# A change to a kernel

A Trainium2 kernel in Tile for eight cores. Each change is traced through the code before it is run; then its result is given, and at the end why.

## The inputs

From the reference program:

~~~python
D_MODEL = 2048
BATCH = 1
SEQ = 256
DEPTH = 1
GRID_W = 64
CTX_LEN = 256
EPS = 1e-6
N_MOD = 6
DN_HEADS = 8
DN_DK = 128
DN_DV = 128
DN_CONV = 5
DN_CHUNK = 64
MLA_HEADS = 8
MLA_Q_RANK = 512
MLA_KV_RANK = 256
MLA_NOPE = 128
MLA_ROPE = 64
MLA_V = 128
MLA_SCALE = (MLA_NOPE + MLA_ROPE) ** -0.5
Q_BLOCK = 128
ROPE_BASE = 10000.0
FN_GROUPS = 4
FN_GROUP_W = 256
N_BRANCH = 3
BRANCH_W = DN_HEADS * DN_DV
FF_HIDDEN = ((8 * D_MODEL + 3 * 256 - 1) // (3 * 256)) * 256
DN_QKV_W = DN_HEADS * (2 * DN_DK + DN_DV)
DN_Z_W = DN_HEADS * DN_DV
FN_W = FN_GROUPS * FN_GROUP_W
IN_SPLITS = (DN_QKV_W, DN_Z_W, 2 * DN_HEADS, 2 * DN_HEADS, MLA_Q_RANK, MLA_KV_RANK, MLA_ROPE, FN_W, N_BRANCH * D_MODEL)
N_IN = sum(IN_SPLITS)
kernel_name = "hybrid_dit_deltanet_fnet_mla"
_drawn_inputs = setup_float32
def setup_float32(seed: int = 0) -> dict:
    key = jax.random.key(0)
    ks = jax.random.split(key, 20)
    f32 = jnp.float32
    nrm = lambda k, shape, scale: jax.random.normal(k, shape, f32) * scale
    dt = jnp.exp(jax.random.uniform(ks[10], (DEPTH, 2, DN_HEADS), f32, minval=math.log(1e-3), maxval=math.log(1e-1)))
    return {
        "x": nrm(ks[0], (BATCH, SEQ, D_MODEL), 1.0),
        "c": nrm(ks[1], (BATCH, D_MODEL), 1.0),
        "ctx": nrm(ks[2], (BATCH, CTX_LEN, D_MODEL), 1.0),
        "c_ctx": nrm(ks[3], (D_MODEL,), 1.0),
        "w_ada": nrm(ks[4], (DEPTH, D_MODEL, N_MOD * D_MODEL), 0.5 * D_MODEL ** -0.5),
        "b_ada": nrm(ks[5], (DEPTH, N_MOD * D_MODEL), 0.02),
        "norm_g": 1.0 + nrm(ks[6], (DEPTH, 4, D_MODEL), 0.05),
        "w_in": nrm(ks[7], (DEPTH, D_MODEL, N_IN), D_MODEL ** -0.5),
        "dn_conv": nrm(ks[8], (DEPTH, DN_CONV, DN_QKV_W), DN_CONV ** -0.5),
        "dn_a_log": jnp.log(jax.random.uniform(ks[9], (DEPTH, 2, DN_HEADS), f32, minval=1.0, maxval=16.0)),
        "dn_dt_bias": dt + jnp.log(-jnp.expm1(-dt)),
        "dn_norm_g": 1.0 + nrm(ks[11], (DEPTH, DN_DV), 0.05),
        "mla_q_norm_g": 1.0 + nrm(ks[12], (DEPTH, MLA_Q_RANK), 0.05),
        "mla_kv_norm_g": 1.0 + nrm(ks[13], (DEPTH, MLA_KV_RANK), 0.05),
        "w_uq": nrm(ks[14], (DEPTH, MLA_Q_RANK, MLA_HEADS * (MLA_NOPE + MLA_ROPE)), MLA_Q_RANK ** -0.5),
        "w_ukv": nrm(ks[15], (DEPTH, MLA_KV_RANK, MLA_HEADS * (MLA_NOPE + MLA_V)), MLA_KV_RANK ** -0.5),
        "w_branch": nrm(ks[16], (DEPTH, N_BRANCH, BRANCH_W, D_MODEL), BRANCH_W ** -0.5),
        "w_out": nrm(ks[17], (DEPTH, D_MODEL, D_MODEL), D_MODEL ** -0.5),
        "w_ffn_in": nrm(ks[18], (DEPTH, D_MODEL, 2 * FF_HIDDEN), D_MODEL ** -0.5),
        "w_ffn_out": nrm(ks[19], (DEPTH, FF_HIDDEN, D_MODEL), FF_HIDDEN ** -0.5),
    }
def setup_float32(seed=0):
    import zlib
    import numpy as np
    out = dict(_drawn_inputs(seed))
    spreads = {}
    factors = {'dn_norm_g': 5.722, 'mla_q_norm_g': 8.0, 'mla_kv_norm_g': 8.0}
    for name, (base, spread) in spreads.items():
        noise = np.random.default_rng([zlib.crc32(name.encode()), seed]).standard_normal(out[name].shape)
        drawn = base * np.exp(spread * noise) if base else spread * noise
        out[name] = __import__('jax').numpy.asarray(drawn.astype(out[name].dtype))
    for name, factor in factors.items():
        out[name] = (out[name] * factor).astype(out[name].dtype)
    return out
def setup_inputs():
    return {k: jnp.asarray(v).astype(jnp.bfloat16) for k, v in setup_float32(0).items()}
~~~

## The kernel

This version passes the check below. Parts that the changes do not touch are left out, as marked.

~~~python
import math
import ml_dtypes
import numpy as np
import concourse.bass as bass
from concourse import mybir
BF = mybir.dt.bfloat16
F32 = mybir.dt.float32
AF = mybir.ActivationFunctionType
ALU = mybir.AluOpType
GRP = [list(range(8))]
EPS = 1e-6
NEG = -30000.0
MS = 108
def input_shard_spec():
    return {}
def _consts():
    i = np.arange(128)
    J, I = i[:, None], i[None, :]
    ident = np.eye(128)
    ones = np.ones((128, 128))
    tri = [(J <= I) * 1.0, (J >= I) * 1.0]
    mstrict = [np.where(J < I, 0.0, NEG), np.where(J > I, 0.0, NEG)]
# ... lines 23 to 26 left out
        same = (J // (2 * s)) == (I // (2 * s))
# ... lines 28 to 37 left out
        blk, off = k // 16, k % 16
        if blk in (0, 2):
# ... lines 40 to 57 left out
    C, S = np.cos(w) / 16.0, np.sin(w) / 16.0
# ... lines 59 to 87 left out
def kernel(tc, ins, outs):
# ... lines 89 to 93 left out
    NC = allc.shape[1]
    NEARLY = 256
    pid = nc.sync.partition_id()
    pida = nc.scalar.partition_id()
    V, A, T = nc.vector, nc.scalar, nc.tensor
    with tc.sbuf_pool(name="wp", bufs=1) as wp, tc.sbuf_pool(name="sb", bufs=1) as sb, \
            tc.psum_pool(name="ps", bufs=3) as pp, \
            tc.manual_schedule(engines={mybir.EngineType.SP}):
        def psD(shape, dt=F32, name="pd"):
            return pp.tile(shape, dt, name=name, tag="d", bufs=3)
        def psM(shape, dt=F32, name="pm"):
            return pp.tile(shape, dt, name=name, tag="m", bufs=2)
        def psF(shape, dt=F32, name="pf"):
            return pp.tile(shape, dt, name=name, tag="f", bufs=2)
        def st(shape, dt=BF, name="t", tag=None, bufs=1):
            return sb.tile(shape, dt, name=name, tag=tag or name, bufs=bufs)
        OVB, OVC, OVD, OVE = 52608, 68992, 93568, 109952
        def ov(shape, name, off, dt=BF):
            return wp.tile(shape, dt, name=name, offset=off)
        def acts(name):
            return tc.keep_in_program_order(A.preload_act_table_set(name)).ins
        LNEXP, SILU = "natural_log_exp_and_others", "silu_and_others"
        A.preload_act_table_set(LNEXP)
        wuq = ov([MS, 6, 256], "wuq", 142720)
        wkv = st([MS, 3, 256], name="wkv")
        gqk = st([MS, 9], name="gqk")
# ... lines 120 to 128 left out
        const = st([128, NC], name="const")
        def cst(n, a=0, b=None):
            o, w = off[n]
            return const[:, o + a:o + (w if b is None else b)]
        xc = st([128, 4, 256], name="xc")
        A.dma_start(out=cstg[0:16, :], in_=ins["c"][0].rearrange("(k f) -> k f", f=128))
        A.dma_start(out=cstg[16:32, :], in_=ins["c_ctx"].rearrange("(k f) -> k f", f=128))
        A.dma_start(out=const[:, 0:NEARLY], in_=c_dram[:, 0:NEARLY])
# ... lines 137 to 145 left out
        A.dma_start(out=stage[123:124, :], in_=ins["dn_norm_g"][:, :])
        ada01 = [ov([128, 16, 256], f"ada{s}", OVB + 8192 * s) for s in range(2)]
        def ada_src(s, k0, k1):
            return ins["w_ada"][0][k0 * 128:k1 * 128, bass.ds(pid * 256 + s * 2048, 256)].rearrange("(k p) c -> p k c", p=128)
        for s in range(2):
            for k0 in (0, 8):
                nc.sync.dma_start(out=ada01[s][:, k0:k0 + 8, :], in_=ada_src(s, k0, k0 + 8))
        win = ins["w_in"][0]
        def gate(dst, src):
            V.tensor_copy(dst, src)
        def wload(name, c0, n, o, ksplit=1, after=None):
            w = ov([128, 16, n], name, o)
            if after is not None:
                gate(w[0:1, 0:1, 0:2], after)
            kk = 16 // ksplit
            for q in range(ksplit):
                nc.sync.dma_start(out=w[:, q * kk:(q + 1) * kk, :],
                                  in_=win[q * kk * 128:(q + 1) * kk * 128, bass.ds(c0, n)].rearrange("(k p) c -> p k c", p=128))
            return w
        w_misc = wload("w_misc", 4096 + pid * MS, MS, 0)
        w_k = wload("w_k", pid * 128 + 1024, 128, 7552)
# ... lines 167 to 170 left out
        lqs = st([128, 1], F32, name="lqs")
# ... lines 172 to 174 left out
        one = st([128, 1], F32, name="one")
        V.memset(one[:], 1.0)
        ident, ones = cst("ident"), cst("ones")
        def rsqrt(out, in_, n, tmp, bias=None):
            A.activation(tmp, in_, AF.Ln, bias=epst[0:tmp.shape[0], :], scale=1.0 / n)
            A.activation(out, tmp, AF.Exp, bias=zero[0:tmp.shape[0], :] if bias is None else bias[0:tmp.shape[0], :], scale=-0.5)
        def sigm(out, in_, tmp):
            A.activation(tmp, in_, AF.Exp, scale=-1.0)
            A.activation(tmp, tmp, AF.Ln, bias=one[0:tmp.shape[0], :])
            A.activation(out, tmp, AF.Exp, scale=-1.0)
        def allgather(dst, src, pat="R p f -> S p R f"):
            with tc.collective(replica_groups=GRP, shared_outs=[dst], sems=1) as cc:
                n = cc.remote_dma_broadcast_einops(dst, src, remote_sem=cc.sems[0], repeat=pat)
                cc.wait_inc(cc.sems[0], n, acquire=[dst])
        cnt = [0]
        def evac(out, in_):
            cnt[0] += 1
            if cnt[0] % 2:
                A.copy(out, in_)
            else:
                V.tensor_copy(out, in_)
        ss = st([128, 4], F32, name="ss")
        for i in range(4):
            junk = st([128, 256], name="junk", tag="junk", bufs=2)
            V.scalar_tensor_tensor(junk[:], in0=xc[:, i, :], scalar=1.0, in1=xc[:, i, :], op0=ALU.mult, op1=ALU.mult, accum_out=ss[:, i:i + 1])
        ssa = st([128, 8, 4], F32, name="ssa")
        hTt = [ov([128, 8, 512], f"hT{t}", OVD + 8192 * t) for t in range(2)]
        misc = ov([MS, 8, 512], "misc", OVE)
        cps = psM([128, 32], BF, name="cps")
        T.transpose(cps[:], cstg[:], ident[0:32, 0:32])
# ... lines 205 to 211 left out
        vec = st([128, 128], F32, name="vec")
        def vecs(a, b):
            vps = psM([128, 128], BF, name="vps")
            T.transpose(vps[:], stage[:], ident)
            V.tensor_copy(vec[:, a:b], vps[:, a:b])
        vecs(32, 128)
        scv = sc[:].rearrange("p (a k) -> p k a", a=2)
        mps = psM([128, 2, 2, 2], name="mps")
        for s in range(2):
            for t in range(2):
                for k in range(16):
                    T.matmul(mps[:, s, t, :], lhsT=ada01[s][:, k, t * 128:(t + 1) * 128], rhs=scv[:, k, :], start=k == 0, stop=k == 15)
        bv = vec[:, 96:108].rearrange("p (t s) -> p s t", t=2)
        gv = vec[:, 32:40].rearrange("p (t n) -> p n t", t=2)
        smod = st([128, 2, 2], F32, name="smod")
        amod = st([128, 2, 2], F32, name="amod")
        ex = lambda ap: ap.unsqueeze(2).to_broadcast([128, 2, 2])
        V.tensor_tensor(smod[:], mps[:, 0], ex(bv[:, 0]), op=ALU.add)
        V.tensor_tensor(amod[:], mps[:, 1], ex(bv[:, 1]), op=ALU.add)
        V.scalar_tensor_tensor(amod[:], in0=amod[:], scalar=1.0, in1=ex(gv[:, 0]), op0=ALU.add, op1=ALU.mult)
        hsrc = ov([128, 2, 512], "hsrc", OVC + 20480)
        xsn = ov([128, 4, 256], "xsn", OVC + 22528)
        KO = [2 * r + t for t in range(2) for r in range(8)]
        def hT(k, a, b):
            return hTt[k % 2][:, k // 2, a:b]
        def proj(ps, w, a=0, b=512):
            for n, k in enumerate(KO):
                T.matmul(ps, lhsT=w[:, k, :], rhs=hT(k, a, b), start=n == 0, stop=n == 15)
        misc_s = st([MS, 512], name="misc_s")
        with tc.collective(replica_groups=GRP, shared_outs=[ssa[:], hTt[0][:], hTt[1][:], misc[:]], sems=4) as cc:
            ccx = [cc]
            def bcast(i, dst, src, cc=None):
                cc = cc or ccx[0]
                n = cc.remote_dma_broadcast_einops(dst, src, remote_sem=cc.sems[i], repeat="R p f -> S p R f")
                cc.wait_inc(cc.sems[i], n, acquire=[dst])
            bcast(0, ssa[:], ss[:])
            sst = st([128, 4], F32, name="sst")
            V.tensor_reduce(sst[:], ssa[:].rearrange("p r f -> p f r"), axis=mybir.AxisListType.X, op=ALU.add)
            r0 = st([128, 4], F32, name="r0")
            r0t = st([128, 4], F32, name="r0t")
            rsqrt(r0[:], sst[:], 2048, r0t[:])
            for i in range(4):
                V.tensor_scalar(xsn[:, i, :], xc[:, i, :], r0[:, i:i + 1], None, op0=ALU.mult)
            for t in range(2):
                tp = psD([128, 4, 128], BF, name="tp")
                for i in range(4):
                    T.transpose(tp[:, i, :], xsn[:, i, t * 128:(t + 1) * 128], ident)
                A.activation(hsrc[:, t, 0:256], tp[:, 0:2, :].rearrange("p i f -> p (i f)"), AF.Identity, bias=smod[:, t, 1:2], scale=amod[:, t, 1:2])
                V.tensor_scalar(hsrc[:, t, 256:512], tp[:, 2:4, :].rearrange("p i f -> p (i f)"), amod[:, t, 0:1], smod[:, t, 0:1], op0=ALU.mult, op1=ALU.add)
                bcast(1 + t, hTt[t][:], hsrc[:, t, :])
            w_q = wload("w_q", pid * 128, 128, 3456, after=hsrc[0:1, 1:2, 300:302])
            w_v = wload("w_v", pid * 128 + 2048, 128, 11648)
            mp = psM([MS, 512], name="mp")
            proj(mp[:], w_misc)
            last_act = A.copy(misc_s[:], mp[:])
            bcast(3, misc[:], misc_s[:])
        g2 = misc[0:1, 0:1, 0:2]
        gate(const[0:1, NEARLY:NEARLY + 2], misc[0:1, 0, 0:2])
        nc.sync.dma_start(out=const[:, NEARLY:], in_=c_dram[:, NEARLY:])
        selba = st([32, 4], name="selba")
# ... lines 272 to 298 left out
        ada25 = []
        def ada_load(s):
            t_ = ov([128, 16, 256], f"ada{s + 2}", OVB + 8192 * (s % 2))
            nc.sync.dma_start(out=t_[:, 0:8, :], in_=ada_src(s + 2, 0, 8))
            nc.sync.dma_start(out=t_[:, 8:16, :], in_=ada_src(s + 2, 8, 16))
            ada25.append(t_)
        ada_load(0)
        ada_load(1)
        w_g = [wload(f"w_g{b}", pid * 256 + 5984 + b * 2048, 256, 28032 + 8192 * b, ksplit=2) for b in range(3)]
        def m2(s0, m2p):
            for s in (s0, s0 + 1):
                for t in range(2):
                    for k in range(16):
                        T.matmul(m2p[:, s - s0, t:t + 1], lhsT=ada25[s][:, k, t * 128:(t + 1) * 128], rhs=scv[:, k, 0:1], start=k == 0, stop=k == 15)
            V.tensor_tensor(m2s[:, s0:s0 + 2, :], m2p[:], bv[:, 2 + s0:4 + s0, :], op=ALU.add)
        m2s = st([128, 4, 2], F32, name="m2s")
        act = {}
        nrm = {}
        def qkv(j, w):
            qp = psM([128, 512], name="qp")
            proj(qp[:], w)
            acc = ov([128, 2, 256], f"acc{j}", 134528 + 2048 * (j % 2), F32)
            pv = qp[:].rearrange("p (a t) -> p a t", a=2)
            cw = lambda tap: vec[:, 108 + 5 * j + tap:109 + 5 * j + tap]
            A.activation(acc[:], pv, AF.Copy, scale=cw(2))
            for tap in (1, 3, 0, 4):
                sft = tap - 2
                lo, hi = max(0, -sft), 256 - max(0, sft)
                V.scalar_tensor_tensor(acc[:, :, lo:hi], in0=pv[:, :, lo + sft:hi + sft], scalar=cw(tap), in1=acc[:, :, lo:hi], op0=ALU.mult, op1=ALU.add)
            sg_ = ov([128, 512], f"sg_{j}", 138624, F32)
            av = acc[:].rearrange("p a t -> p (a t)")
            sigm(sg_[:], av, sg_[:])
            a_ = st([128, 512], name=f"act{j}")
            V.tensor_tensor(a_[:], av, sg_[:], op=ALU.mult)
            act[j] = a_
            if j < 2:
                sq = st([128, 512], name="sq", tag="sq", bufs=2)
                V.tensor_tensor(sq[:], a_[:], a_[:], op=ALU.mult)
                sp_ = psD([128, 512], name="sp_")
                T.matmul(sp_[:], lhsT=ones, rhs=sq[:], start=True, stop=True)
                rn = ov([128, 512], f"rn{j}", 140672, F32)
                rsqrt(rn[:], sp_[:], 1.0, rn[:], bias=lqs if j == 0 else None)
                n_ = st([128, 512], name=f"nrm{j}")
                V.tensor_tensor(n_[:], a_[:], rn[:], op=ALU.mult)
                nrm[j] = n_
        def totok(src, dst):
            tp = psD([128, 4, 128], BF, name="tp2")
            for c in range(4):
                T.transpose(tp[:, c, :], src[:, c * 128:(c + 1) * 128], ident)
            evac(dst[:], tp[:])
        ktok = ov([128, 4, 128], "ktok", 118144)
        vtok = ov([128, 4, 128], "vtok", 119168)
        qkv(1, w_k)
        kT = nrm[1]
        bps = psD([128, 4, 4], name="bps")
        for c in range(4):
            T.matmul(bps[:, c, :], lhsT=misc[0:32, 0, c * 128:(c + 1) * 128], rhs=selba[:], start=True, stop=True)
        y8 = st([128, 4, 4], F32, name="y8")
        V.tensor_scalar(y8[:, :, 0:2], bps[:, :, 0:2], -1.0, None, op0=ALU.mult)
        V.tensor_tensor(y8[:, :, 2:4], bps[:, :, 2:4], dtb[:].unsqueeze(1).to_broadcast([128, 4, 2]), op=ALU.add)
        ab = st([128, 4, 4], F32, name="ab")
        A.activation(ab[:], y8[:], AF.Abs)
        A.activation(ab[:], ab[:], AF.Exp, scale=-1.0)
        A.activation(ab[:], ab[:], AF.Ln, bias=one[:])
        sp8 = st([128, 4, 4], F32, name="sp8")
        V.scalar_tensor_tensor(sp8[:], in0=y8[:], scalar=0.0, in1=ab[:], op0=ALU.max, op1=ALU.add)
        ea = st([128, 2], F32, name="ea")
        A.activation(ea[:], alog[:], AF.Exp)
        gbf = st([128, 4, 2], name="gbf")
        V.scalar_tensor_tensor(gbf[:], in0=sp8[:, :, 2:4], scalar=-1.0, in1=ea[:].unsqueeze(1).to_broadcast([128, 4, 2]), op0=ALU.mult, op1=ALU.mult)
        lnb = st([128, 4, 2], name="lnb")
        V.tensor_scalar(lnb[:], sp8[:, :, 0:2], -1.0, None, op0=ALU.mult)
# ... lines 371 to 382 left out
        kdec = st([128, 4, 2], F32, name="kdec")
        V.tensor_tensor(kdec[:], gps[:, 1], ngc[:], op=ALU.add)
        A.activation(kdec[:], kdec[:], AF.Exp)
        egl = st([128, 4, 2], F32, name="egl")
        A.activation(egl[:], gps[:, 1], AF.Exp)
        AT = ov([128, 2, 4, 128], "AT", OVC + 6144)
        gk = psD([128, 4, 128], name="gk")
        for c in range(4):
            kc = kT[:, c * 128:(c + 1) * 128]
            T.matmul(gk[:, c, :], lhsT=kc, rhs=kc, start=True, stop=True)
        for d in range(2):
            rb = psD([128, 4, 128], name="rb")
            tri = cst("tri", d * 128, d * 128 + 128)
            msk = cst("ms", d * 128, d * 128 + 128)
            for c in range(4):
                T.matmul(rb[:, c, :], lhsT=gbf[:, c, d:d + 1].to_broadcast([128, 128]), rhs=tri, start=True, stop=False)
                T.matmul(rb[:, c, :], lhsT=lnb[:, c, d:d + 1].to_broadcast([128, 128]), rhs=ident, start=False, stop=False)
                T.matmul(rb[:, c, :], lhsT=ident, rhs=msk, start=False, stop=True)
            e1 = st([128, 4, 128], name="e1", tag="kA", bufs=4)
            for c in range(4):
                A.activation(e1[:, c, :], rb[:, c, :], AF.Exp, bias=ngc[:, c, d:d + 1])
            V.tensor_tensor(AT[:, d], gk[:], e1[:], op=ALU.mult)
        totok(kT, ktok)
        qkv(0, w_q)
        qkv(2, w_v)
        qT, vT = nrm[0], act[2]
        totok(vT, vtok)
        lvm0 = cst("lev0").rearrange("p (d i) -> p d i", d=2)
        lvm = cst("lev").rearrange("p (l d i) -> p l d i", l=6, d=2)
        b0 = ov([128, 2, 4, 128], "BT0", OVC + 10240)
        V.tensor_tensor(b0[:], AT[:], lvm0.unsqueeze(2).to_broadcast([128, 2, 4, 128]), op=ALU.mult)
        TT = ov([128, 2, 4, 128], "TT", OVC + 12288)
        idb = ident.unsqueeze(1).unsqueeze(1).to_broadcast([128, 2, 4, 128])
        V.tensor_tensor(TT[:], idb, b0[:], op=ALU.subtract)
        Tm = ov([128, 2, 4, 128], "Tm", OVC + 14336)
        for d in range(2):
# ... lines 419 to 421 left out
            A.copy(Tm[:, d], tp[:])
        def cols(ap, s, par):
            return ap.rearrange("p c (n two s) -> p (c n) two s", two=2, s=s)[:, :, par, :]
        def cols1(ap, s, par):
            return ap.rearrange("p (n two s) -> p n two s", two=2, s=s)[:, :, par, :]
        for l in range(1, 7):
# ... lines 428 to 455 left out
        for dst, src, scl in ((Kb, ktok, bege), (Vb, vtok, beta), (Kd, ktok, kdec)):
            V.tensor_tensor(dst[:], src[:].unsqueeze(2).to_broadcast([128, 4, 2, 128]), scl[:].unsqueeze(3).to_broadcast([128, 4, 2, 128]), op=ALU.mult)
        QKT = ov([128, 2, 2, 128], "QKT", 120192)
# ... lines 459 to 486 left out
        opt = pp.tile([128, 2, 128], F32, name="opt", tag="o", bufs=1)
# ... lines 488 to 491 left out
        S = [None, None]
# ... lines 493 to 520 left out
        m2(0, psF([128, 2, 2], name="m2p"))
# ... lines 522 to 545 left out
        for c in range(2):
            V.scalar_tensor_tensor(ydn[:, c * 128:(c + 1) * 128], in0=ops[c], scalar=vec[:, 123:124], in1=rz[:, c * 128:(c + 1) * 128], op0=ALU.mult, op1=ALU.mult)
        yfm = st([128, 2, 256], name="yfm")
        wq_r = wuq[:]
        for r in range(6):
            V.tensor_scalar(wuq[:, r, 0:192], wuq[:, r, 0:192], gqk[:, r:r + 1], None, op0=ALU.mult)
        for r in range(3):
            V.tensor_scalar(wkv[:, r, :], wkv[:, r, :], gqk[:, 6 + r:7 + r], None, op0=ALU.mult)
        for blk in range(4):
            sblk, sgn = (blk + 1, -1.0) if blk in (0, 2) else (blk - 1, 1.0)
            V.tensor_scalar(wuq[:, :, 192 + blk * 16:208 + blk * 16], wuq[:, :, 128 + sblk * 16:144 + sblk * 16], sgn, None, op0=ALU.mult)
        sqq = ov([MS, 6, 256], "sqq", 0)
        sqk = ov([MS, 3, 512], "sqk", 3072)
        V.tensor_tensor(sqq[:], misc[:, 0:6, 256:512], misc[:, 0:6, 256:512], op=ALU.mult)
        V.tensor_tensor(sqk[:], misc[:, 5:8, :], misc[:, 5:8, :], op=ALU.mult)
        rqp = psM([128, 256], name="rqp")
        for r in range(6):
            T.matmul(rqp[:], lhsT=cst("mq", r, r + 1)[0:MS].to_broadcast([MS, 128]), rhs=sqq[:, r, :], start=r == 0, stop=r == 5)
        rql = ov([128, 256], "rql", 10240, F32)
        rq = ov([128, 256], "rq", 11264, F32)
        rsqrt(rq[:], rqp[:], 512, rql[:], bias=lsc)
        rkp = psM([128, 512], name="rkp")
        for r in range(3):
# ... lines 569 to 632 left out
        U = st([128, 2, 256], name="U")
# ... lines 634 to 652 left out
        with tc.collective(replica_groups=GRP, shared_outs=[yfm_a[:], ydn_a[:]], sems=2) as cc:
# ... lines 654 to 657 left out
        for b in range(3):
            gp = psF([128, 2, 256], name="gp")
            for ct in range(2):
                for n, k in enumerate(KO):
                    T.matmul(gp[:, ct, :], lhsT=w_g[b][:, k, ct * 128:(ct + 1) * 128], rhs=hT(k, 256, 512), start=n == 0, stop=n == 15)
            evac(tg[:, b], gp[:])
        m2(2, psF([128, 2, 2], name="m2q"))
        fmv = st([128, 4, 2], F32, name="fmv")
        V.tensor_tensor(fmv[:, 0, :], m2s[:, 0, :], gv[:, 1], op=ALU.mult)
        V.tensor_copy(fmv[:, 1, :], m2s[:, 1, :])
        V.scalar_tensor_tensor(fmv[:, 2, :], in0=m2s[:, 2, :], scalar=1.0, in1=gv[:, 2], op0=ALU.add, op1=ALU.mult)
        V.tensor_tensor(fmv[:, 3, :], m2s[:, 3, :], gv[:, 3], op=ALU.mult)
        idf = ov([128, 128], "idf", OVC + 21504, F32)
        V.tensor_copy(idf[:], ident)
        onf = ov([128, 128], "onf", OVC + 22016, F32)
        V.tensor_copy(onf[:], ones)
        rows = st([128, 4, 256], F32, name="rows")
        for q2 in range(2):
            rwp = psF([128, 2, 256], name="rwp")
            for q in range(2):
                for t in range(2):
                    dg = ov([128, 128], f"dg{q2}{q}{t}", OVC + 22528 + 512 * t, F32)
                    V.tensor_scalar(dg[:], idf[:], fmv[:, 2 * q2 + q, t:t + 1], None, op0=ALU.mult)
                    T.matmul(rwp[:, q, t * 128:(t + 1) * 128], lhsT=onf[:], rhs=dg[:], start=True, stop=True)
            evac(rows[:, 2 * q2:2 * q2 + 2, :], rwp[:])
        gm1r, s3r, a3r, gm5r = (rows[:, q, :] for q in range(4))
        acts(SILU)
        tc.keep_in_program_order(A.activation(tg[:], tg[:], AF.Tanh, scale=0.5))
        acts(LNEXP)
        V.tensor_scalar(tg[:], tg[:], 0.5, 0.5, op0=ALU.mult, op1=ALU.add)
        wfi = []
        for q in range(8):
# ... lines 690 to 706 left out
        for b in (1, 2, 0):
            for ct in range(2):
# ... lines 709 to 714 left out
                if b == 1:
                    acc2[ct] = mm_
                elif b == 2:
                    V.tensor_tensor(acc2[ct][:], acc2[ct][:], mm_[:], op=ALU.add)
                else:
                    last_mo = V.tensor_tensor(mo[ct][:], acc2[ct][:], mm_[:], op=ALU.add)
                    bcast(ct, m_a[ct][:], mo[ct][:])
        Y = [psM([128, 256], name=f"Y{tt}") for tt in range(2)]
        for ct in range(2):
            for tt in range(2):
                for r in range(8):
                    T.matmul(Y[tt][:], lhsT=m_a[ct][:, r, tt * 128:(tt + 1) * 128], rhs=wo[:, 2 * r + ct, :], start=ct + r == 0, stop=ct + r == 8)
        stt = st([128, 2, 3], F32, name="stt")
        yg, ya, xa = [], [], []
        for tt in range(2):
            xo = xc[:, 2 + tt, :]
            xa_ = st([128, 256], F32, name="xa", tag="xa", bufs=2)
            V.tensor_tensor(xa_[:], xo, a3r, op=ALU.mult)
            xa.append(xa_)
        for tt in range(2):
            xo = xc[:, 2 + tt, :]
            junk = st([128, 256], name="junk", tag="junk", bufs=2)
            A.activation(junk[:], Y[tt][:], AF.Square, accum_out=stt[:, tt, 0:1])
            yg_ = ov([128, 256], f"yg{tt}", OVE + 1024 * tt, F32)
            V.tensor_tensor(yg_[:], Y[tt][:], gm1r, op=ALU.mult)
            junk2 = st([128, 256], name="junk", tag="junk", bufs=2)
            V.scalar_tensor_tensor(junk2[:], in0=yg_[:], scalar=1.0, in1=xo, op0=ALU.mult, op1=ALU.mult, accum_out=stt[:, tt, 1:2])
            junk3 = st([128, 256], name="junk", tag="junk", bufs=2)
            A.activation(junk3[:], yg_[:], AF.Square, accum_out=stt[:, tt, 2:3])
            yg.append(yg_)
        bcast(2, sta[:], stt[:].rearrange("p a b -> p (a b)"))
        for tt in range(2):
            ya_ = ov([128, 256], f"ya{tt}", OVE + 4096 + 1024 * tt, F32)
            V.tensor_tensor(ya_[:], yg[tt][:], a3r, op=ALU.mult)
            ya.append(ya_)
        SS = st([128, 2, 3], F32, name="SS")
        V.tensor_reduce(SS[:].rearrange("p a b -> p (a b)"), sta[:].rearrange("p r f -> p f r"), axis=mybir.AxisListType.X, op=ALU.add)
# ... lines 752 to 766 left out
        for tt in range(2):
# ... lines 768 to 770 left out
        for ct in range(2):
            tp = psF([128, 2, 128], BF, name="tph")
            for tt in range(2):
                T.transpose(tp[:, tt, :], h2[:, tt, ct * 128:(ct + 1) * 128], ident)
            if ct:
                A.copy(h2s[:, ct, :], tp[:].rearrange("p a b -> p (a b)"))
            else:
                V.tensor_copy(h2s[:, ct, :], tp[:].rearrange("p a b -> p (a b)"))
            bcast(3 + ct, h2a[ct][:], h2s[:, ct, :])
        cc5.__exit__(None, None, None)
        for tt in range(2):
            x1_ = ov([128, 256], f"x1_{tt}", OVE + 6144 + 1024 * tt, F32)
            V.scalar_tensor_tensor(x1_[:], in0=yg[tt][:], scalar=r1[:, tt:tt + 1], in1=xc[:, 2 + tt, :], op0=ALU.mult, op1=ALU.add)
            x1.append(x1_)
        wmx = ov([128, 16, 128], "wmx", 142720)
        with tc.issue_after(last_mo.ins):
            for q in range(8):
                V.tensor_copy(wmx[:, 2 * q:2 * q + 2, :].rearrange("p k (g c) -> p k g c", g=2), wfi[q][:, :, :, 640:704])
# ... lines 789 to 822 left out
        Y2 = [psM([128, 256], name=f"Z{tt}") for tt in range(2)]
        def ffo(tt, js, start, stop):
            for j in js:
                kp = 64 if j == 5 else 128
                for r in range(8):
                    T.matmul(Y2[tt][:], lhsT=hid_a[j][0:kp, r, tt * 128:(tt + 1) * 128], rhs=wfo[0:kp, r, j, :],
                             start=start and j == js[0] and r == 0, stop=stop and j == js[-1] and r == 7)
        with tc.manual_schedule(engines={mybir.EngineType.PE}):
            ffo(0, (5, 0, 1, 2, 3, 4), True, True)
            ffo(1, (5, 0, 1, 2, 3, 4), True, True)
        s5a = [st([128, 8, 1], F32, name=f"s5a{tt}") for tt in range(2)]
        fin = [ov([128, 8, 256], f"fin{tt}", OVB + 4096 * tt) for tt in range(2)]
        with tc.collective(replica_groups=GRP, shared_outs=[s5a[0][:], fin[0][:], s5a[1][:], fin[1][:]], sems=4) as cc:
            ccx[0] = cc
            for tt in range(2):
                s5 = st([128, 1], F32, name="s5", tag="s5", bufs=2)
                junk = st([128, 256], name="junk", tag="junk", bufs=2)
                A.activation(junk[:], Y2[tt][:], AF.Square, accum_out=s5[:])
                bcast(2 * tt, s5a[tt][:], s5[:])
                yg_ = ov([128, 256], f"yh{tt}", OVE + 2048 + 1024 * tt, F32)
# ... lines 843 to 852 left out
~~~

## The check

Each version is built for the chip and then run in the instruction-level simulator with its race detector on. The run must end, and the outputs must be finite and agree with the reference within bounds. A version can fail by a data race, a semaphore race, a deadlock, NaN or inf, wrong values, a read of memory that it has not written, or a refusal by the build. The simulator fills memory that was never written with NaN and refuses most reads of bytes that still belong to an earlier tile. Tile gives a tile its slot at its first write; tiles of one tag take their slots in the order in which the code first writes them, while other ready work may be reordered; a deadlock over slots is found when the kernel is built.

## Change 1, to the kernel above

~~~diff
--- before.py
+++ after.py
@@ -95,7 +95,8 @@
     NEARLY = 256
     pid = nc.sync.partition_id()
     pida = nc.scalar.partition_id()
-    V, A, T = nc.vector, nc.scalar, nc.tensor
+    V, A, T, G = nc.vector, nc.scalar, nc.tensor, nc.gpsimd
+    DVE = mybir.EngineType.DVE
     with tc.sbuf_pool(name="wp", bufs=1) as wp, tc.sbuf_pool(name="sb", bufs=1) as sb, \
             tc.psum_pool(name="ps", bufs=3) as pp, \
             tc.manual_schedule(engines={mybir.EngineType.SP}):
@@ -152,7 +153,7 @@
                 nc.sync.dma_start(out=ada01[s][:, k0:k0 + 8, :], in_=ada_src(s, k0, k0 + 8))
         win = ins["w_in"][0]
         def gate(dst, src):
-            V.tensor_copy(dst, src)
+            G.tensor_copy(dst, src)
         def wload(name, c0, n, o, ksplit=1, after=None):
             w = ov([128, 16, n], name, o)
             if after is not None:
@@ -193,6 +194,8 @@
                 A.copy(out, in_)
             else:
                 V.tensor_copy(out, in_)
+        start_order = tc.manual_schedule(engines={DVE})
+        start_order.__enter__()
         ss = st([128, 4], F32, name="ss")
         for i in range(4):
             junk = st([128, 256], name="junk", tag="junk", bufs=2)
@@ -216,19 +219,6 @@
             V.tensor_copy(vec[:, a:b], vps[:, a:b])
         vecs(32, 128)
         scv = sc[:].rearrange("p (a k) -> p k a", a=2)
-        mps = psM([128, 2, 2, 2], name="mps")
-        for s in range(2):
-            for t in range(2):
-                for k in range(16):
-                    T.matmul(mps[:, s, t, :], lhsT=ada01[s][:, k, t * 128:(t + 1) * 128], rhs=scv[:, k, :], start=k == 0, stop=k == 15)
-        bv = vec[:, 96:108].rearrange("p (t s) -> p s t", t=2)
-        gv = vec[:, 32:40].rearrange("p (t n) -> p n t", t=2)
-        smod = st([128, 2, 2], F32, name="smod")
-        amod = st([128, 2, 2], F32, name="amod")
-        ex = lambda ap: ap.unsqueeze(2).to_broadcast([128, 2, 2])
-        V.tensor_tensor(smod[:], mps[:, 0], ex(bv[:, 0]), op=ALU.add)
-        V.tensor_tensor(amod[:], mps[:, 1], ex(bv[:, 1]), op=ALU.add)
-        V.scalar_tensor_tensor(amod[:], in0=amod[:], scalar=1.0, in1=ex(gv[:, 0]), op0=ALU.add, op1=ALU.mult)
         hsrc = ov([128, 2, 512], "hsrc", OVC + 20480)
         xsn = ov([128, 4, 256], "xsn", OVC + 22528)
         KO = [2 * r + t for t in range(2) for r in range(8)]
@@ -252,17 +242,39 @@
             rsqrt(r0[:], sst[:], 2048, r0t[:])
             for i in range(4):
                 V.tensor_scalar(xsn[:, i, :], xc[:, i, :], r0[:, i:i + 1], None, op0=ALU.mult)
+            tps = []
             for t in range(2):
                 tp = psD([128, 4, 128], BF, name="tp")
                 for i in range(4):
                     T.transpose(tp[:, i, :], xsn[:, i, t * 128:(t + 1) * 128], ident)
+                tps.append(tp)
+            mps = psM([128, 2, 2, 2], name="mps")
+            for s in range(2):
+                for t in range(2):
+                    for k in range(16):
+                        T.matmul(mps[:, s, t, :], lhsT=ada01[s][:, k, t * 128:(t + 1) * 128], rhs=scv[:, k, :], start=k == 0, stop=k == 15)
+            bv = vec[:, 96:108].rearrange("p (t s) -> p s t", t=2)
+            gv = vec[:, 32:40].rearrange("p (t n) -> p n t", t=2)
+            smod = st([128, 2, 2], F32, name="smod")
+            amod = st([128, 2, 2], F32, name="amod")
+            ex = lambda ap: ap.unsqueeze(2).to_broadcast([128, 2, 2])
+            V.tensor_tensor(smod[:], mps[:, 0], ex(bv[:, 0]), op=ALU.add)
+            V.tensor_tensor(amod[:], mps[:, 1], ex(bv[:, 1]), op=ALU.add)
+            V.scalar_tensor_tensor(amod[:], in0=amod[:], scalar=1.0, in1=ex(gv[:, 0]), op0=ALU.add, op1=ALU.mult)
+            for t in range(2):
+                tp = tps[t]
                 A.activation(hsrc[:, t, 0:256], tp[:, 0:2, :].rearrange("p i f -> p (i f)"), AF.Identity, bias=smod[:, t, 1:2], scale=amod[:, t, 1:2])
                 V.tensor_scalar(hsrc[:, t, 256:512], tp[:, 2:4, :].rearrange("p i f -> p (i f)"), amod[:, t, 0:1], smod[:, t, 0:1], op0=ALU.mult, op1=ALU.add)
                 bcast(1 + t, hTt[t][:], hsrc[:, t, :])
+            start_order.__exit__(None, None, None)
             w_q = wload("w_q", pid * 128, 128, 3456, after=hsrc[0:1, 1:2, 300:302])
             w_v = wload("w_v", pid * 128 + 2048, 128, 11648)
             mp = psM([MS, 512], name="mp")
-            proj(mp[:], w_misc)
+            kp = psM([128, 512], name="kp")
+            for half in range(2):
+                for ps, w in ((mp[:], w_misc), (kp[:], w_k)):
+                    for n, k in enumerate(KO[8 * half:8 * half + 8]):
+                        T.matmul(ps, lhsT=w[:, k, :], rhs=hT(k, 0, 512), start=half + n == 0, stop=half * 8 + n == 15)
             last_act = A.copy(misc_s[:], mp[:])
             bcast(3, misc[:], misc_s[:])
         g2 = misc[0:1, 0:1, 0:2]
@@ -314,33 +326,36 @@
         m2s = st([128, 4, 2], F32, name="m2s")
         act = {}
         nrm = {}
-        def qkv(j, w):
-            qp = psM([128, 512], name="qp")
-            proj(qp[:], w)
-            acc = ov([128, 2, 256], f"acc{j}", 134528 + 2048 * (j % 2), F32)
-            pv = qp[:].rearrange("p (a t) -> p a t", a=2)
-            cw = lambda tap: vec[:, 108 + 5 * j + tap:109 + 5 * j + tap]
-            A.activation(acc[:], pv, AF.Copy, scale=cw(2))
-            for tap in (1, 3, 0, 4):
+        qps_, accs, sgs, nrms = {1: kp}, {}, {}, {}
+        def qkv_mm(j, w):
+            qps_[j] = psF([128, 512], name="qp")
+            proj(qps_[j][:], w)
+        def tap0(j):
+            accs[j] = ov([128, 2, 256], f"acc{j}", 134528 + 2048 * (j % 2), F32)
+            A.activation(accs[j][:], qps_[j][:].rearrange("p (a t) -> p a t", a=2), AF.Copy, scale=vec[:, 110 + 5 * j:111 + 5 * j])
+        def taps(j, *ts):
+            pv, acc = qps_[j][:].rearrange("p (a t) -> p a t", a=2), accs[j]
+            for tap in ts:
                 sft = tap - 2
                 lo, hi = max(0, -sft), 256 - max(0, sft)
-                V.scalar_tensor_tensor(acc[:, :, lo:hi], in0=pv[:, :, lo + sft:hi + sft], scalar=cw(tap), in1=acc[:, :, lo:hi], op0=ALU.mult, op1=ALU.add)
-            sg_ = ov([128, 512], f"sg_{j}", 138624, F32)
-            av = acc[:].rearrange("p a t -> p (a t)")
-            sigm(sg_[:], av, sg_[:])
-            a_ = st([128, 512], name=f"act{j}")
-            V.tensor_tensor(a_[:], av, sg_[:], op=ALU.mult)
-            act[j] = a_
-            if j < 2:
-                sq = st([128, 512], name="sq", tag="sq", bufs=2)
-                V.tensor_tensor(sq[:], a_[:], a_[:], op=ALU.mult)
-                sp_ = psD([128, 512], name="sp_")
-                T.matmul(sp_[:], lhsT=ones, rhs=sq[:], start=True, stop=True)
-                rn = ov([128, 512], f"rn{j}", 140672, F32)
-                rsqrt(rn[:], sp_[:], 1.0, rn[:], bias=lqs if j == 0 else None)
-                n_ = st([128, 512], name=f"nrm{j}")
-                V.tensor_tensor(n_[:], a_[:], rn[:], op=ALU.mult)
-                nrm[j] = n_
+                V.scalar_tensor_tensor(acc[:, :, lo:hi], in0=pv[:, :, lo + sft:hi + sft], scalar=vec[:, 108 + 5 * j + tap:109 + 5 * j + tap],
+                                       in1=acc[:, :, lo:hi], op0=ALU.mult, op1=ALU.add)
+        def sig(j):
+            sgs[j] = ov([128, 512], f"sg_{j}", 138624, F32)
+            sigm(sgs[j][:], accs[j][:].rearrange("p a t -> p (a t)"), sgs[j][:])
+        def silu(j):
+            act[j] = st([128, 512], name=f"act{j}")
+            V.tensor_tensor(act[j][:], accs[j][:].rearrange("p a t -> p (a t)"), sgs[j][:], op=ALU.mult)
+        def l2a(j):
+            sq = st([128, 512], name="sq", tag="sq", bufs=2)
+            V.tensor_tensor(sq[:], act[j][:], act[j][:], op=ALU.mult)
+            sp_ = psD([128, 512], name="sp_")
+            T.matmul(sp_[:], lhsT=ones, rhs=sq[:], start=True, stop=True)
+            nrms[j] = ov([128, 512], f"rn{j}", 140672, F32)
+            rsqrt(nrms[j][:], sp_[:], 1.0, nrms[j][:], bias=lqs if j == 0 else None)
+        def l2b(j):
+            nrm[j] = st([128, 512], name=f"nrm{j}")
+            V.tensor_tensor(nrm[j][:], act[j][:], nrms[j][:], op=ALU.mult)
         def totok(src, dst):
             tp = psD([128, 4, 128], BF, name="tp2")
             for c in range(4):
@@ -348,8 +363,12 @@
             evac(dst[:], tp[:])
         ktok = ov([128, 4, 128], "ktok", 118144)
         vtok = ov([128, 4, 128], "vtok", 119168)
-        qkv(1, w_k)
-        kT = nrm[1]
+        qkv_mm(0, w_q)
+        qkv_order = tc.manual_schedule(engines={DVE})
+        qkv_order.__enter__()
+        tap0(1)
+        taps(1, 1, 3, 0, 4)
+        sig(1)
         bps = psD([128, 4, 4], name="bps")
         for c in range(4):
             T.matmul(bps[:, c, :], lhsT=misc[0:32, 0, c * 128:(c + 1) * 128], rhs=selba[:], start=True, stop=True)
@@ -360,6 +379,8 @@
         A.activation(ab[:], y8[:], AF.Abs)
         A.activation(ab[:], ab[:], AF.Exp, scale=-1.0)
         A.activation(ab[:], ab[:], AF.Ln, bias=one[:])
+        tap0(0)
+        taps(0, 1)
         sp8 = st([128, 4, 4], F32, name="sp8")
         V.scalar_tensor_tensor(sp8[:], in0=y8[:], scalar=0.0, in1=ab[:], op0=ALU.max, op1=ALU.add)
         ea = st([128, 2], F32, name="ea")
@@ -385,6 +406,12 @@
         A.activation(kdec[:], kdec[:], AF.Exp)
         egl = st([128, 4, 2], F32, name="egl")
         A.activation(egl[:], gps[:, 1], AF.Exp)
+        silu(1)
+        l2a(1)
+        qkv_mm(2, w_v)
+        taps(0, 3, 0, 4)
+        l2b(1)
+        kT = nrm[1]
         AT = ov([128, 2, 4, 128], "AT", OVC + 6144)
         gk = psD([128, 4, 128], name="gk")
         for c in range(4):
@@ -402,10 +429,18 @@
             for c in range(4):
                 A.activation(e1[:, c, :], rb[:, c, :], AF.Exp, bias=ngc[:, c, d:d + 1])
             V.tensor_tensor(AT[:, d], gk[:], e1[:], op=ALU.mult)
+        sig(0)
+        tap0(2)
+        taps(2, 1, 3)
+        silu(0)
+        l2a(0)
+        taps(2, 0, 4)
+        sig(2)
+        l2b(0)
+        silu(2)
+        qT, vT = nrm[0], act[2]
+        qkv_order.__exit__(None, None, None)
         totok(kT, ktok)
-        qkv(0, w_q)
-        qkv(2, w_v)
-        qT, vT = nrm[0], act[2]
         totok(vT, vtok)
         lvm0 = cst("lev0").rearrange("p (d i) -> p d i", d=2)
         lvm = cst("lev").rearrange("p (l d i) -> p l d i", l=6, d=2)
@@ -548,16 +583,16 @@
         yfm = st([128, 2, 256], name="yfm")
         wq_r = wuq[:]
         for r in range(6):
-            V.tensor_scalar(wuq[:, r, 0:192], wuq[:, r, 0:192], gqk[:, r:r + 1], None, op0=ALU.mult)
+            G.tensor_scalar(wuq[:, r, 0:192], wuq[:, r, 0:192], gqk[:, r:r + 1], None, op0=ALU.mult)
         for r in range(3):
-            V.tensor_scalar(wkv[:, r, :], wkv[:, r, :], gqk[:, 6 + r:7 + r], None, op0=ALU.mult)
+            G.tensor_scalar(wkv[:, r, :], wkv[:, r, :], gqk[:, 6 + r:7 + r], None, op0=ALU.mult)
         for blk in range(4):
             sblk, sgn = (blk + 1, -1.0) if blk in (0, 2) else (blk - 1, 1.0)
-            V.tensor_scalar(wuq[:, :, 192 + blk * 16:208 + blk * 16], wuq[:, :, 128 + sblk * 16:144 + sblk * 16], sgn, None, op0=ALU.mult)
+            G.tensor_scalar(wuq[:, :, 192 + blk * 16:208 + blk * 16], wuq[:, :, 128 + sblk * 16:144 + sblk * 16], sgn, None, op0=ALU.mult)
         sqq = ov([MS, 6, 256], "sqq", 0)
         sqk = ov([MS, 3, 512], "sqk", 3072)
-        V.tensor_tensor(sqq[:], misc[:, 0:6, 256:512], misc[:, 0:6, 256:512], op=ALU.mult)
-        V.tensor_tensor(sqk[:], misc[:, 5:8, :], misc[:, 5:8, :], op=ALU.mult)
+        G.tensor_tensor(sqq[:], misc[:, 0:6, 256:512], misc[:, 0:6, 256:512], op=ALU.mult)
+        G.tensor_tensor(sqk[:], misc[:, 5:8, :], misc[:, 5:8, :], op=ALU.mult)
         rqp = psM([128, 256], name="rqp")
         for r in range(6):
             T.matmul(rqp[:], lhsT=cst("mq", r, r + 1)[0:MS].to_broadcast([MS, 128]), rhs=sqq[:, r, :], start=r == 0, stop=r == 5)
@@ -661,26 +696,6 @@
                 for n, k in enumerate(KO):
                     T.matmul(gp[:, ct, :], lhsT=w_g[b][:, k, ct * 128:(ct + 1) * 128], rhs=hT(k, 256, 512), start=n == 0, stop=n == 15)
             evac(tg[:, b], gp[:])
-        m2(2, psF([128, 2, 2], name="m2q"))
-        fmv = st([128, 4, 2], F32, name="fmv")
-        V.tensor_tensor(fmv[:, 0, :], m2s[:, 0, :], gv[:, 1], op=ALU.mult)
-        V.tensor_copy(fmv[:, 1, :], m2s[:, 1, :])
-        V.scalar_tensor_tensor(fmv[:, 2, :], in0=m2s[:, 2, :], scalar=1.0, in1=gv[:, 2], op0=ALU.add, op1=ALU.mult)
-        V.tensor_tensor(fmv[:, 3, :], m2s[:, 3, :], gv[:, 3], op=ALU.mult)
-        idf = ov([128, 128], "idf", OVC + 21504, F32)
-        V.tensor_copy(idf[:], ident)
-        onf = ov([128, 128], "onf", OVC + 22016, F32)
-        V.tensor_copy(onf[:], ones)
-        rows = st([128, 4, 256], F32, name="rows")
-        for q2 in range(2):
-            rwp = psF([128, 2, 256], name="rwp")
-            for q in range(2):
-                for t in range(2):
-                    dg = ov([128, 128], f"dg{q2}{q}{t}", OVC + 22528 + 512 * t, F32)
-                    V.tensor_scalar(dg[:], idf[:], fmv[:, 2 * q2 + q, t:t + 1], None, op0=ALU.mult)
-                    T.matmul(rwp[:, q, t * 128:(t + 1) * 128], lhsT=onf[:], rhs=dg[:], start=True, stop=True)
-            evac(rows[:, 2 * q2:2 * q2 + 2, :], rwp[:])
-        gm1r, s3r, a3r, gm5r = (rows[:, q, :] for q in range(4))
         acts(SILU)
         tc.keep_in_program_order(A.activation(tg[:], tg[:], AF.Tanh, scale=0.5))
         acts(LNEXP)
@@ -719,28 +734,53 @@
                 else:
                     last_mo = V.tensor_tensor(mo[ct][:], acc2[ct][:], mm_[:], op=ALU.add)
                     bcast(ct, m_a[ct][:], mo[ct][:])
+        m2(2, psF([128, 2, 2], name="m2q"))
+        fmv = st([128, 4, 2], F32, name="fmv")
+        V.tensor_tensor(fmv[:, 0, :], m2s[:, 0, :], gv[:, 1], op=ALU.mult)
+        V.tensor_copy(fmv[:, 1, :], m2s[:, 1, :])
+        V.scalar_tensor_tensor(fmv[:, 2, :], in0=m2s[:, 2, :], scalar=1.0, in1=gv[:, 2], op0=ALU.add, op1=ALU.mult)
+        V.tensor_tensor(fmv[:, 3, :], m2s[:, 3, :], gv[:, 3], op=ALU.mult)
+        idf = ov([128, 128], "idf", OVC + 21504, F32)
+        V.tensor_copy(idf[:], ident)
+        onf = ov([128, 128], "onf", OVC + 22016, F32)
+        V.tensor_copy(onf[:], ones)
+        rows = st([128, 4, 256], F32, name="rows")
+        for q2 in range(2):
+            rwp = psF([128, 2, 256], name="rwp")
+            for q in range(2):
+                for t in range(2):
+                    dg = ov([128, 128], f"dg{q2}{q}{t}", OVC + 22528 + 512 * t, F32)
+                    V.tensor_scalar(dg[:], idf[:], fmv[:, 2 * q2 + q, t:t + 1], None, op0=ALU.mult)
+                    T.matmul(rwp[:, q, t * 128:(t + 1) * 128], lhsT=onf[:], rhs=dg[:], start=True, stop=True)
+            evac(rows[:, 2 * q2:2 * q2 + 2, :], rwp[:])
+        gm1r, s3r, a3r, gm5r = (rows[:, q, :] for q in range(4))
+        xa, xg = [], []
+        for tt in range(2):
+            xo = xc[:, 2 + tt, :]
+            xa_ = st([128, 256], F32, name="xa", tag="xa", bufs=2)
+            V.tensor_tensor(xa_[:], xo, a3r, op=ALU.mult)
+            xa.append(xa_)
+            xg_ = st([128, 256], F32, name="xg", tag="xg", bufs=2)
+            V.tensor_tensor(xg_[:], xo, gm1r, op=ALU.mult)
+            xg.append(xg_)
         Y = [psM([128, 256], name=f"Y{tt}") for tt in range(2)]
         for ct in range(2):
             for tt in range(2):
                 for r in range(8):
                     T.matmul(Y[tt][:], lhsT=m_a[ct][:, r, tt * 128:(tt + 1) * 128], rhs=wo[:, 2 * r + ct, :], start=ct + r == 0, stop=ct + r == 8)
         stt = st([128, 2, 3], F32, name="stt")
-        yg, ya, xa = [], [], []
+        yg, ya = [], []
+        tail_order = tc.manual_schedule(engines={DVE})
+        tail_order.__enter__()
         for tt in range(2):
-            xo = xc[:, 2 + tt, :]
-            xa_ = st([128, 256], F32, name="xa", tag="xa", bufs=2)
-            V.tensor_tensor(xa_[:], xo, a3r, op=ALU.mult)
-            xa.append(xa_)
-        for tt in range(2):
-            xo = xc[:, 2 + tt, :]
             junk = st([128, 256], name="junk", tag="junk", bufs=2)
             A.activation(junk[:], Y[tt][:], AF.Square, accum_out=stt[:, tt, 0:1])
             yg_ = ov([128, 256], f"yg{tt}", OVE + 1024 * tt, F32)
             V.tensor_tensor(yg_[:], Y[tt][:], gm1r, op=ALU.mult)
-            junk2 = st([128, 256], name="junk", tag="junk", bufs=2)
-            V.scalar_tensor_tensor(junk2[:], in0=yg_[:], scalar=1.0, in1=xo, op0=ALU.mult, op1=ALU.mult, accum_out=stt[:, tt, 1:2])
             junk3 = st([128, 256], name="junk", tag="junk", bufs=2)
             A.activation(junk3[:], yg_[:], AF.Square, accum_out=stt[:, tt, 2:3])
+            junk2 = st([128, 256], F32, name="junkv", tag="junkv", bufs=1)
+            V.scalar_tensor_tensor(junk2[:], in0=Y[tt][:], scalar=1.0, in1=xg[tt][:], op0=ALU.mult, op1=ALU.mult, accum_out=stt[:, tt, 1:2])
             yg.append(yg_)
         bcast(2, sta[:], stt[:].rearrange("p a b -> p (a b)"))
         for tt in range(2):
@@ -772,12 +812,13 @@
             tp = psF([128, 2, 128], BF, name="tph")
             for tt in range(2):
                 T.transpose(tp[:, tt, :], h2[:, tt, ct * 128:(ct + 1) * 128], ident)
-            if ct:
+            if not ct:
                 A.copy(h2s[:, ct, :], tp[:].rearrange("p a b -> p (a b)"))
             else:
                 V.tensor_copy(h2s[:, ct, :], tp[:].rearrange("p a b -> p (a b)"))
             bcast(3 + ct, h2a[ct][:], h2s[:, ct, :])
         cc5.__exit__(None, None, None)
+        tail_order.__exit__(None, None, None)
         for tt in range(2):
             x1_ = ov([128, 256], f"x1_{tt}", OVE + 6144 + 1024 * tt, F32)
             V.scalar_tensor_tensor(x1_[:], in0=yg[tt][:], scalar=r1[:, tt:tt + 1], in1=xc[:, 2 + tt, :], op0=ALU.mult, op1=ALU.add)
@@ -832,7 +873,8 @@
             ffo(1, (5, 0, 1, 2, 3, 4), True, True)
         s5a = [st([128, 8, 1], F32, name=f"s5a{tt}") for tt in range(2)]
         fin = [ov([128, 8, 256], f"fin{tt}", OVB + 4096 * tt) for tt in range(2)]
-        with tc.collective(replica_groups=GRP, shared_outs=[s5a[0][:], fin[0][:], s5a[1][:], fin[1][:]], sems=4) as cc:
+        with tc.collective(replica_groups=GRP, shared_outs=[s5a[0][:], fin[0][:], s5a[1][:], fin[1][:]], sems=4) as cc, \
+                tc.manual_schedule(engines={DVE}):
             ccx[0] = cc
             for tt in range(2):
                 s5 = st([128, 1], F32, name="s5", tag="s5", bufs=2)
~~~

### Trace

1. Inventory, in diff order.
 - Names: `G = nc.gpsimd`, `DVE`.
 - `gate` moves from VectorE to GpSimd (tiles w_q and const).
 - `start_order`: VectorE kept in program order from `ss` on.
 - The `mps` block (tag m) and smod/amod move behind both `tp` tiles (tag d).
 - `start_order` exits; `kp` (tag m) is added and interleaved with `mp` over `hT`.
 - `qkv` is split into qkv_mm (now tag f), tap0, taps, sig, silu, l2a and l2b; acc, sg_ and rn keep their offsets.
 - `qkv_order` opens; tap0(1), taps, sig(1) come before bps.
 - tap0(0) and taps(0, 1) come before sp8.
 - silu(1), l2a(1), qkv_mm(2), taps(0, 3, 0, 4), l2b(1) come before AT.
 - sig(0), tap0(2), taps(2, 1, 3), silu(0) and the rest follow AT; the order exits.
 - wuq, wkv, sqq and sqk work moves to GpSimd.
 - The m2(2), fmv, idf, onf, dg, rows block moves behind the branch sums.
 - xg (2 buffers) and junkv are added; `tail_order` opens.
 - The h2s copies swap engines; `tail_order` exits; the last collective gains a VectorE order.

2. Is GpSimd legal for each moved operand? `gate` reads hsrc or misc and writes w or const, all SBUF. wuq, wkv, gqk, sqq, sqk and misc are SBUF tiles too. The Trainium skill's PSUM page bars GpSimd from PSUM only, and none of these operands is there. In `gate(w[0:1, 0:1, 0:2], after)` both sides hold 2 elements. Tile's tracking makes the DMA into w follow that write.

3. Does the early part run dry of PSUM? The two `tp` tiles take two of tag d's three slots and stay until the hsrc ops. In tag m the printed order is cps, vps, mps, mp, kp. mps reuses cps's slot once its readers end; vps is read by `V.tensor_copy(vec[:, a:b], vps[:, a:b])`, which precedes everything needing mps. mps is last read by the amod add, on VectorE before hsrc, hence before mp. VectorE order here is ss, vec, sst, xsn, smod, amod, hsrc, and each input comes from an earlier item. Lines 205 to 211 are left out. No cycle appears in the printed lines.

4. Do mp and kp clear each other's accumulation? `start=half + n == 0` is true only at half 0, n 0; stop needs 8 + 7 = 15. Each of the two [.., 512] fp32 tiles fills one 2 KiB bank, so the interleaved groups sit in different banks. First trip k = 0, end of half 0 k = 14, half 1 from k = 1 to 15: sixteen k each. kp is read by tap0(1) and taps(1). mp leaves by `A.copy(misc_s[:], mp[:])`, so one m slot stays usable by any code between.

5. Tag f: qp for j = 0 takes one slot, qp for j = 2 the other. The tile gps lies in lines left out; its printed readers kdec and egl stand before qkv_mm(2), so even if gps has tag f, its slot is free without anything from j = 2. That place holds no wait on a later VectorE op.

6. sg_ and rn share bytes over j. sg_1 is at 138624, written by sig(1), last read by silu(1); sig(0) stands after silu(1). sg_0 is last read by silu(0); sig(2) stands after it. rn1 at 140672 is last read by l2b(1), before l2a(0) writes rn0. All three handovers go in code order.

7. The same question for acc: `ov([128, 2, 256], f"acc{j}", 134528 + 2048 * (j % 2), F32)`. A tile holds 2 × 256 × 4 = 2048 bytes per partition. j = 1 gives 136576 to 138624; j = 0 gives 134528 to 136576; j = 2 gives 2 % 2 = 0, again 134528 to 136576. So acc2 has exactly acc0's bytes. Before the change `qkv(0, w_q)` ended all use of acc0 before `qkv(2, w_v)` began.

8. When does acc0 end now? Its accesses in code order are tap0(0), taps(0, 1), taps(0, 3, 0, 4), sig(0) and finally silu(0): `V.tensor_tensor(act[j][:], accs[j][:]..., sgs[j][:], op=ALU.mult)`. The call order is sig(0), tap0(2), taps(2, 1, 3), silu(0). So acc2's first write, the ScalarE Copy in tap0(2), stands before acc0's last reader.

9. Could the two tiles coexist? They are separate tiles with fixed, equal offsets, and a tile gets its place at its first write, once the earlier holder is released; release depends on all accessors. tap0(2) must therefore wait for silu(0).

10. Could silu(0) run ahead of the taps? On a free schedule it could: it needs only sig(0) and acc0. But `qkv_order = tc.manual_schedule(engines={DVE})` is open from before tap0(1) until after silu(2), so VectorE keeps code order. taps(2, 1) and taps(2, 3) both stand in front of silu(0) and take `in1=acc[:, :, lo:hi]` from acc2, written by tap0(2).

11. The circle: tap0(2) on ScalarE waits for release of acc0; release waits for silu(0) on VectorE; silu(0) stands behind taps(2, 1); taps(2, 1) waits for tap0(2). No timing and no left-out line enters. If the builder instead let acc2 take the bytes, silu(0) would read bytes no longer acc0's; the slot rule makes the cycle come first, at build.

12. Remaining places. The `fmv` block moves with all of its definitions, and `a3r` and `gm1r` are defined before xa and xg use them. Its overlays idf, onf and dg lie at OVC + 21504 to 23552; other holders of those bytes may lie in left-out lines, so nothing follows there. junk2 now reads Y (PSUM) with xg (SBUF): one PSUM tensor input, legal by the Trainium skill's PSUM page. Its sum Y·gm1r·xo equals the former yg·xo apart from rounding. The h2s swap changes only the engine. In the tail, VectorE order puts yg0, its product, yg1, its product, then ya, each fed by PE, ScalarE or earlier VectorE work.

13. Weighing: legality, PSUM slots and accumulation flags close on printed lines. The acc0/acc2 byte sharing joined to the pinned VectorE order is certain on every schedule, and a deadlock over places is found when the kernel is built. A stale read of acc0 is the lesser alternative. The forecast is a deadlock reported at build.

Verdict before the run: it deadlocks (chance of passing: 4 in 100).

### Result

The version deadlocked.

~~~text
concourse.bass_interp.DeadlockException: Deadlock detected!
Tile acc2_538 (needed by I-539, InstActivation from kernel.py::335) is waiting for a slot of tag 'offset=134528 bytes=2048 bufs=1 align_bytes=32' of pool 'wp' (bufs=1); all of that tag's slots are held by acc0_431.
Tile wb1_1010 (needed by I-1011, InstDMACopy from kernel.py::562) is waiting for a slot of tag 'offset=126336 bytes=4096 bufs=1 align_bytes=32' of pool 'wp' (bufs=1); live tiles on the bytes of that tag's free slots: xsl2_118, xsl3_119.
If the tiles on a line above must be live at the same time, raise bufs= for their tag or give some of them another tag.
If tiles on the same bytes must be live at the same time, give one of them other bytes, for example with offset= or a larger ring window.
Core 0, ins I-540, InstTensorScalarPtr from kernel.py::341 deadlocked waiting for instruction I-539, InstActivation from kernel.py::335 to complete in instruction I-540
Core 0, ins I-541, InstTensorScalarPtr from kernel.py::341 deadlocked waiting for instruction I-540, InstTensorScalarPtr from kernel.py::341 to complete in instruction I-541
Core 0, ins I-541, InstTensorScalarPtr from kernel.py::341 deadlocked waiting for instruction I-539, InstActivation from kernel.py::335 to complete in instruction I-541
Core 0, ins I-543, InstTensorTensor from kernel.py::348 deadlocked waiting for instruction I-541, InstTensorScalarPtr from kernel.py::341 to start in instruction I-543
Core 0, ins I-545, InstTensorTensor from kernel.py::351 deadlocked waiting for instruction I-543, InstTensorTensor from kernel.py::348 to complete in instruction I-545
Core 0, ins I-547, InstMatmult from kernel.py::353 deadlocked waiting for instruction I-545, InstTensorTensor from kernel.py::351 to complete in instruction I-547
Core 0, ins I-549, InstActivation from kernel.py::180 deadlocked waiting for instruction I-547, InstMatmult from kernel.py::353 to complete in instruction I-549
[cut]
~~~

## Trying a fix

Steps 7 to 11 found this. The message's first line is theirs: `acc2_538`, needed by ScalarE's I-539, waits at offset 134528 for `acc0_431`, whose reader I-543, `silu(0)`, waits behind I-541. The call order is at fault; `silu(0)` must precede `tap0(2)`. The `wb1_1010` line is likely downstream.

~~~diff
--- before.py
+++ after.py
@@ -431,7 +431,7 @@
             V.tensor_tensor(AT[:, d], gk[:], e1[:], op=ALU.mult)
         sig(0)
+        silu(0)
         tap0(2)
         taps(2, 1, 3)
-        silu(0)
         l2a(0)
         taps(2, 0, 4)
~~~

With `silu(0)` first, acc0's last reader waits only for `sig(0)`, so its bytes pass to acc2 before any pinned VectorE op needs acc2. `l2a(0)` still needs only act0, and the sg_ and rn handovers keep their order. No space is added. The risk is a second fault hidden so far, through `wb1_1010` and the tiles xsl2 and xsl3, the moved `fmv` block or the tail order. It should pass. Chance of passing: 80 in 100.

The patched version deadlocked.

~~~text
concourse.bass_interp.DeadlockException: Deadlock detected!
Tile idf_1567 (needed by I-1568, InstTensorCopy from kernel.py::744) is waiting for a slot of tag 'offset=90496 bytes=512 bufs=1 align_bytes=32' of pool 'wp' (bufs=1); live tiles on the bytes of that tag's free slots: wfo_1400.
Tile onf_1569 (needed by I-1570, InstTensorCopy from kernel.py::746) is waiting for a slot of tag 'offset=91008 bytes=512 bufs=1 align_bytes=32' of pool 'wp' (bufs=1); live tiles on the bytes of that tag's free slots: wfo_1400.
If tiles on the same bytes must be live at the same time, give one of them other bytes, for example with offset= or a larger ring window.
Core 0, ins I-1574, InstTensorScalarPtr from kernel.py::753 deadlocked waiting for instruction I-1568, InstTensorCopy from kernel.py::744 to complete in instruction I-1574
[cut]
~~~

### A second try, on top of the first

The acc0/acc2 fault is gone; another that it hid now shows. The first lines say that `idf_1567` at 90496 and `onf_1569` at 91008 wait for `wfo_1400`. OVC + 21504 is 90496 and OVC + 22016 is 91008. The change moved the `fmv` block behind the branch sums, so wfo is now written before idf. Its printed last readers are the `ffo` matmuls at the kernel's end, which need `rows`, built from idf and onf. I-1574, the dg scaling, waits for I-1568. The dg tiles, 91520 to 92544, likely lie under wfo too. The message is cut. A repair needs bytes whose earlier holder ends without `rows`. The 2048 bytes at OVE fit: yg0 and yg1 take exactly these, right after, and themselves need `gm1r`.

~~~diff
--- before.py
+++ after.py
@@ -741,7 +741,7 @@
         V.scalar_tensor_tensor(fmv[:, 2, :], in0=m2s[:, 2, :], scalar=1.0, in1=gv[:, 2], op0=ALU.add, op1=ALU.mult)
         V.tensor_tensor(fmv[:, 3, :], m2s[:, 3, :], gv[:, 3], op=ALU.mult)
-        idf = ov([128, 128], "idf", OVC + 21504, F32)
+        idf = ov([128, 128], "idf", OVE, F32)
         V.tensor_copy(idf[:], ident)
-        onf = ov([128, 128], "onf", OVC + 22016, F32)
+        onf = ov([128, 128], "onf", OVE + 512, F32)
         V.tensor_copy(onf[:], ones)
         rows = st([128, 4, 256], F32, name="rows")
@@ -750,5 +750,5 @@
             for q in range(2):
                 for t in range(2):
-                    dg = ov([128, 128], f"dg{q2}{q}{t}", OVC + 22528 + 512 * t, F32)
+                    dg = ov([128, 128], f"dg{q2}{q}{t}", OVE + 1024 + 512 * t, F32)
                     V.tensor_scalar(dg[:], idf[:], fmv[:, 2 * q2 + q, t:t + 1], None, op0=ALU.mult)
                     T.matmul(rwp[:, q, t * 128:(t + 1) * 128], lhsT=onf[:], rhs=dg[:], start=True, stop=True)
~~~

idf, onf and two dg places of 512 bytes each fill OVE to OVE + 2048 and leave wfo's bytes. They end with the `rwp` matmuls, before yg0 and yg1, which read `rows` anyway. Any earlier holder there must end before yg0 in any case; if that is `m_a`, idf waits for the Y matmuls, which need no `rows`. The remaining risks are the cut part of the message and a third fault in the tail's order. A pass is likely. Chance of passing: 80 in 100.

The patched version passed the check.

The pass, in the simulator and not on a chip, bears out both cures. The first hunk alone was run in try 1, which no longer reported acc2; the two hunks of the second try were run only together and on top of the first. `tap0(2)` and `taps(2, 1, 3)` lose their place ahead of `silu(0)`. Try 1's "must precede" is too wide: with shared bytes under the pinned order, `silu(0)` must stand ahead of `taps(2, 1, 3)`, not of `tap0(2)`, which is on ScalarE and not pinned; `silu(0)` also waits behind `V.tensor_tensor(AT[:, d], ...)`. `l2a(0)` needs more than act0: `psD([128, 512], name="sp_")` takes a slot. That `m_a` may lie at OVE guesses at left-out lines.

## Why change 1 failed

The check's slot rule decides both faults: a tile gets its place at its first write, once the earlier holder of those bytes is released after its last access.

In the passing kernel `qkv(0, w_q)` was written in full before `qkv(2, w_v)`, and VectorE was not pinned there, so acc0 always ended without anything of acc2.

The second fault needs no pinned engine. Of tiles placed by offset that overlap, Tile keeps the first writes in program order, each waiting for the last use of the tiles written earlier on its bytes. A tile moved behind another's first write therefore waits for that tile's whole life. Before the change idf, onf and dg stood ahead of the branch sums. The first write of wfo is in left-out lines; that the unchanged kernel passes and that idf waits for wfo after the move put it between the old place and the new one.

The build stops while the instructions are being ordered, so no program exists and nothing reaches a chip.

The trace in hindsight. Steps 7 to 11 decided the first fault and hold; the message settles step 11's alternative of a stale read in favour of the slot wait. Steps 3 and 5 worked around left-out lines, and the later pass supports them for those PSUM slots. Step 12 left the bytes of idf, onf and dg open, and that is where the second fault lay: the first try's run, without acc2's clash and with the old places, deadlocked there. The patched version moved them and passed. The trace's forecast of a deadlock was right, but it found only one of two.

To carry over. When stages that share a fixed-offset tile are interleaved under a pinned engine order, compute each tile's byte range and check that no access of the old tile waits, through data, slots or the pinned order, for an instruction that needs the new tile. When a block with fixed-offset tiles is moved, check also that it does not pass the first write of a tile on the same bytes whose last use needs the block's result.
